# A change to a kernel

A Trainium2 kernel in Tile. Each change is traced through the code before it is run; then its result is given, and at the end why.

## The inputs

From the reference program:

~~~python
D_MODEL = 1024
BATCH = 1
SEQ = 512
DEPTH = 2
N_MIXERS = 4
HEAD_DIM = 64
ROPE_THETA = 500000.0
ROT_DIM = HEAD_DIM // 4
Q_BLOCK = 128
A_HEADS = 16
A_KV_HEADS = 4
A_WINDOW = 128
B_HEADS = 16
B_Q_RANK = 384
B_KV_RANK = 256
B_NOPE = 64
B_ROPE = 32
B_V = 64
C_HEADS = 16
C_KV_HEADS = 4
C_CMP_LEN = 32
C_CMP_STRIDE = 16
C_CMP_HIDDEN = 128
C_SEL_LEN = 64
C_N_SEL = 16
C_WINDOW = 512
D_HEADS = 8
D_SUB = 64
M_GROUPS = 4
M_PER_GROUP = 8
M_EXPERTS = M_GROUPS * M_PER_GROUP
M_TOPK = 2
M_HIDDEN = 512
LN_EPS = 1e-5
RMS_EPS = 1e-6
D_MIX = D_MODEL
N_GROUPS = 4
GROUP_WIDTH = D_MIX // N_GROUPS
N_HEADS_GROUP = GROUP_WIDTH // HEAD_DIM
CONF_KERNEL = 31
SHORT_KERNEL = 3
FFN_KERNEL = 3
D_FF = 2816
BLOCK_Q = 128
RET_CHUNK = 128
ROPE_BASE = 10000.0
NORM_EPS = 1e-6
N_IN_SLICES = 12
D_IN = N_IN_SLICES * GROUP_WIDTH
_drawn_inputs = setup_inputs
def setup_inputs(seed=0):
    out = dict(first_inputs(seed))
    for name, value in second_inputs(seed + 1).items():
        if name != "x":
            out[name + "_2"] = value
    return out
def setup_inputs(seed=0):
    import zlib
    import numpy as np
    out = dict(_drawn_inputs(seed))
    spreads = {}
    factors = {'b_q_norm': 7.01, 'b_kv_norm': 3.987, 'conf_dw_b_2': 2.848, 'conf_ln_b_2': 5.999}
    for name, (base, spread) in spreads.items():
        noise = np.random.default_rng([zlib.crc32(name.encode()), seed]).standard_normal(out[name].shape)
        drawn = base * np.exp(spread * noise) if base else spread * noise
        out[name] = jnp.asarray(drawn.astype(out[name].dtype))
    for name, factor in factors.items():
        out[name] = (out[name] * factor).astype(out[name].dtype)
    return out
~~~

## The kernel

This version passes the check below. Parts that the changes do not touch are left out, as marked.

~~~python
import math
from contextlib import ExitStack
import numpy as np
import concourse.bass as bass
import concourse.tile as tile
from concourse import mybir
from concourse.bass import ds
F32 = mybir.dt.float32
F32R = mybir.dt.float32r
BF16 = mybir.dt.bfloat16
I32 = mybir.dt.int32
U32 = mybir.dt.uint32
AF = mybir.ActivationFunctionType
ALU = mybir.AluOpType
AX = mybir.AxisListType.X
PSUM = bass.MemoryType.PSUM
T = 512
D = 1024
NT = 4
BIG = 1.0e30
LOW = -3.0e38
ALPHA = (2 * 2) ** 0.25
LN_EPS = 1e-5
RMS_EPS = 1e-6
NE = 32
CAP = 64
NB = 35
NWT = 17
# ... lines 29 to 35 stand in the diff
    pos = np.arange(T, dtype=f)
    def rope_table(inv):
        ang = (pos[:, None] * inv[None, :].astype(f)).astype(f).astype(np.float64)
        cos, sin = np.cos(ang).astype(f), np.sin(ang).astype(f)
        t = np.stack([np.concatenate([cos, cos], 1), np.concatenate([-sin, sin], 1)], 1)
        n = t.shape[2]
        return np.ascontiguousarray(t.reshape(NT, 128, 2, n).transpose(1, 0, 2, 3).reshape(128, NT * 2 * n))
    def inv_rope(rot):
        half = rot // 2
        return (f(1.0) / np.power(f(500000.0), np.arange(half, dtype=f) * f(2.0 / rot), dtype=f)).astype(f)
    c["t_rope_a"] = rope_table(inv_rope(16))
    c["t_rope_b"] = rope_table(inv_rope(32))
    c["t_rot"] = rope_table(np.power(f(10000.0), -np.arange(0, 64, 2, dtype=f) / f(64), dtype=f))
    i = np.arange(128)
    prev = np.where(i[None, :] > i[:, None], 0.0, -BIG).astype(f)
    tri = np.where(i[None, :] <= i[:, None], 0.0, -BIG).astype(f)
    stri = np.where(i[None, :] < i[:, None], 0.0, -BIG).astype(f)
    c["t_ident"] = np.eye(128, dtype=f)
    c["t_mask_a"] = np.concatenate([prev, tri], 1)
    c["t_mask_b"] = np.concatenate([np.zeros((128, 384), f), tri], 1)
    c["t_mask_s"] = np.concatenate([np.zeros((128, 384), f), stri], 1)
    c["t_upper"] = (i[:, None] < i[None, :]).astype(f)
    c["t_ones"] = np.ones((128, 128), f)
    c["t_iota"] = np.broadcast_to(np.arange(1, CAP + 1, dtype=f), (128, CAP)).copy()
    c["t_desc"] = np.broadcast_to(np.arange(8, 0, -1, dtype=f), (128, 8)).copy()
    c["t_blk"] = (i[:, None] // 64 == i[None, :] // 64).astype(f) / f(64)
    blk2 = np.zeros((128, 2), f)
    blk2[:64, 0] = 1.0 / 64
    blk2[64:, 1] = 1.0 / 64
    c["t_blk2"] = blk2
    x = np.arange(T)[None, :] - i[:, None]
    dec = []
    for h in range(4):
        lg = math.log1p(-2.0 ** (-5.0 - h))
        dec.append(np.where(x >= 0, np.exp(np.maximum(x, 0) * lg) * 0.125, 0.0))
    c["t_decay"] = np.stack(dec).astype(f)
    return c
class XT:
    def __init__(self, b, n):
        self.tiles = []
        self.grow(b, n)
    def grow(self, b, n):
        for i in range(0, n, 2):
            if n - i >= 2:
                self.tiles.append((b.bt([128, 2, T], F32R, "xh"), b.bt([128, 2, T], F32R, "xl")))
            else:
                t = b.bt([128, 2, T], F32R, "xhl")
                self.tiles.append((t[:, 0:1], t[:, 1:2]))
    def pair(self, k):
        return self.tiles[k // 2]
    def __getitem__(self, k):
        h, l = self.tiles[k // 2]
        return h[:, k % 2], l[:, k % 2]
class Build:
    def __init__(self, tc, I, out, ctx):
        self.tc, self.nc, self.I, self.out = tc, tc.nc, I, out
        nc = self.nc
        pool = lambda n, **k: ctx.enter_context(tc.tile_pool(name=n, bufs=1, **k))
        self.cst = pool("cst")
        self.bigp = pool("bigp")
        self.wtp = pool("wtp")
        self.smp = pool("smp")
        self.rt = pool("rt")
        self.psp = pool("psp", space=PSUM)
        ctx.enter_context(tc.manual_schedule())
        self.live = self.stream = self.n = 0
        self.queue, self.ready, self.taken = [], [], []
        self.prep_as = PREP["a"]
        self.h = [self.cst.tile([128, D], F32, name=f"h{c}") for c in range(NT)]
# ... lines 105 to 111 stand in the diff
            setattr(self, n, self.const("t_" + n, [128, w]))
        self.ident16 = self.cst.tile([128, 128], BF16, name="ident16")
        self.nc.vector.tensor_copy(self.ident16, self.ident)
    def const(self, name, shape):
        t = self.cst.tile(shape, F32, name=name)
        self.nc.sync.dma_start(t, self.I[name])
        return t
    def nm(self, p):
        self.n += 1
        return f"{p}{self.n}"
    def bt(self, shape, dt=F32, name="b"):
        self.live += 1
        assert self.live <= NB, "big slots"
        return self.bigp.tile(shape, dt, name=self.nm(name), tag="big", bufs=NB)
    def free(self, n=1):
        self.live -= n
        assert self.live >= 0
        self.pump()
    def wt(self, shape, dt=F32, name="w"):
        return self.wtp.tile(shape, dt, name=self.nm(name), tag="wt", bufs=NWT)
    def sm(self, cols, name="s"):
        if cols <= 16:
            return self.smp.tile([128, cols], F32, name=self.nm(name), tag="sm", bufs=40)
        return self.smp.tile([128, cols], F32, name=self.nm(name), tag="sml", bufs=8)
    def ps(self, shape, name="p", dt=F32):
        return self.psp.tile(shape, dt, name=self.nm(name), tag="ps", bufs=8)
    def push(self, specs, cap):
        self.queue.extend((sp, cap) for sp in specs)
        self.pump()
    def recap(self, cap):
        self.queue = [(sp, cap) for sp, _ in self.queue]
        self.pump()
    def pump(self):
        while self.queue:
            (parts, shape, split), cap = self.queue[0]
            cost = 2 if split else 1
            if self.live + cost + split > NB or self.stream + cost > cap:
                return
            self.queue.pop(0)
            self.live += cost
            self.stream += cost
            st = self.bigp.tile(shape, F32, name=self.nm("st"), tag="big", bufs=NB)
            for dst, src in parts:
                self.nc.sync.dma_start(dst(st), src)
# ... lines 156 to 161 stand in the diff
        lo = self.bigp.tile(shape, F32R, name=self.nm("lo"), tag="big", bufs=NB)
        nc.scalar.activation(hi, st, AF.Copy)
        (eng or nc.gpsimd).tensor_tensor(out=lo, in0=st, in1=hi.bitcast(F32), op=ALU.subtract)
        e[0], e[1] = (hi, lo), False
    def part(self, name):
        self.prep_as = PREP[name]
        self.recap(self.prep_as[3])
    def prep(self, n=None, age=None, look=None):
        d = self.prep_as
        n, age, look = (d[i] if x is None else x for i, x in enumerate((n, age, look)))
        for e in self.ready[:look]:
            if n and e[1] and e[3] >= age:
                self.split(e)
                n -= 1
            e[3] += 1
    def take(self):
        assert self.ready, (self.live, self.stream)
        if self.ready[0][1]:
            self.split(self.ready[0], self.nc.vector)
        t, _, cost, _ = self.ready.pop(0)
        self.taken.append(cost)
        return t
    def done(self):
        n = sum(self.taken)
        self.taken = []
        self.stream -= n
        self.free(n)
    def spec(self, ap, k0, nk, c0, n):
        src = ap[k0 * 128:(k0 + nk) * 128, c0:c0 + n].rearrange("(k p) c -> p k c", p=128)
        return ([(lambda t: t, src)], [128, nk, n], True)
    def spec_tm(self, ap, c0, n=512, ks=None):
        ks = list(range(ap.shape[0] // 128)) if ks is None else ks
        return [self.spec(ap, ks[i], min(2, len(ks) - i), c0, n) for i in range(0, len(ks), 2)]
    def mm3(self, p, ah, al, bh, bl, first, last):
        nc = self.nc
        nc.tensor.matmul(p, ah, bh, start=first, stop=False)
        nc.tensor.matmul(p, ah, bl, start=False, stop=False)
        nc.tensor.matmul(p, al, bh, start=False, stop=last)
    def tm_block(self, xT, order, consume, n=512, lag=None, late=False, hooks={}):
        ws = []
        while len(ws) < len(order):
            hi, lo = self.take()
            ws += [(hi[:, j], lo[:, j]) for j in range(hi.shape[1])]
        for t in range(NT):
            s = slice(t * 128, (t + 1) * 128)
            if lag == 0:
                self.flush(t)
            p = self.ps([128, 512])[:, :n]
            for i, k in enumerate(order):
                (xh, xl), (wh, wl) = xT[k], ws[i]
# ... lines 212 to 217 stand in the diff
                self.done()
            if not late:
                self.prep()
            consume(t, p)
            if late:
                self.prep(1)
            yield
    def tm_block_k(self, xT, order, consume, n=512):
        pp = [self.ps([128, 512])[:, :n] for _ in range(NT)]
        for i, k in enumerate(order):
            if i % 2 == 0:
                hi, lo = self.take()
            for t in range(NT):
                s = slice(t * 128, (t + 1) * 128)
                self.mm3(pp[t], xT[k][0][:, s], xT[k][1][:, s], hi[:, i % 2], lo[:, i % 2], i == 0, i == len(order) - 1)
            if i % 2 or i == len(order) - 1:
                self.done()
                self.prep()
                if i < len(order) - 1:
                    yield
        for t in range(NT):
            consume(t, pp[t])
        yield
    def fm(self, xT, consume):
        hi, lo = self.take()
        p = self.ps([128, T])
        for k in range(8):
            self.mm3(p, hi[:, k], lo[:, k], xT[k][0], xT[k][1], k == 0, k == 7)
        self.done()
        self.prep()
        consume(p)
    def split_to(self, *parts):
        for hi, _, src in parts:
            self.nc.scalar.activation(hi, src, AF.Copy)
        for hi, lo, src in parts:
            self.nc.vector.tensor_tensor(out=lo, in0=src, in1=hi.bitcast(F32), op=ALU.subtract)
    def rstd(self, var, eps, out=None):
        nc = self.nc
        n = var.shape[1]
        r = self.sm(n)
        nc.gpsimd.tensor_scalar(r, var, eps, None, op0=ALU.add)
        nc.gpsimd.tensor_tensor(r, r, self.mhalf.to_broadcast([128, n]), op=ALU.pow)
        return r
    def brow(self, *vs):
        t = self.bt([128, D], F32, "gb")
        n = 0
        for v in vs:
            w = v.shape[-1]
            self.nc.sync.dma_start(t[:, n:n + w], v.rearrange("(o d) -> o d", o=1).broadcast_to([128, w]))
            n += w
        return t
    def ln_half(self, c, j, st):
        self.nc.vector.bn_stats(st[:, 6 * j:6 * j + 6], self.h[c][:, 512 * j:512 * j + 512])
    def ln_chunk(self, c, gb, between=None, st=None):
        nc = self.nc
        h = self.h[c]
        if st is None:
            st = self.sm(12)
            self.ln_half(c, 0, st)
        self.ln_half(c, 1, st)
        mv = self.sm(2)
        nc.vector.bn_aggr(mv, st)
        r = self.rstd(mv[:, 1:2], LN_EPS)
        nc.vector.scalar_tensor_tensor(h, h, mv[:, 0:1], gb[0], op0=ALU.subtract, op1=ALU.mult)
        if between:
            between()
        for s in (slice(0, 512), slice(512, 1024)):
            nc.vector.scalar_tensor_tensor(h[:, s], h[:, s], r, gb[1][:, s], op0=ALU.mult, op1=ALU.add)
    def rstd2(self, ss, eps):
        nc = self.nc
        r = self.sm(1)
        nc.gpsimd.tensor_tensor(r, ss[:, 0:1], ss[:, 1:2], op=ALU.add)
        nc.gpsimd.tensor_scalar(r, r, 1.0 / D, eps, op0=ALU.mult, op1=ALU.add)
        nc.gpsimd.tensor_tensor(r, r, self.mhalf, op=ALU.pow)
        return r
    def ln_parts(self, c, gb, su):
        nc = self.nc
        h = [self.h[c][:, q * 512:(q + 1) * 512] for q in range(2)]
        nm, v = self.sm(1), self.sm(2)
        nc.vector.tensor_scalar(nm, su[:, 0:1], su[:, 1:2], -1.0 / D, op0=ALU.add, op1=ALU.mult)
        for q in range(2):
            nc.scalar.activation(self.junk, h[q], AF.Square, bias=nm, accum_out=v[:, q:q + 1])
        r = self.rstd2(v, LN_EPS)
        x = [self.wt([128, 512], F32, "lm") for _ in range(2)]
        yield
        for q in range(2):
            nc.vector.scalar_tensor_tensor(x[q], h[q], nm, gb[0][:, q * 512:(q + 1) * 512], op0=ALU.add, op1=ALU.mult)
        yield
        for q in range(2):
            nc.vector.scalar_tensor_tensor(h[q], x[q], r, gb[1][:, q * 512:(q + 1) * 512], op0=ALU.mult, op1=ALU.add)
        yield
    def t_chunk(self, srcs, c):
        nc = self.nc
        if self.xT is None:
            self.xT = XT(self, 8)
        xT = self.xT
        s = slice(c * 128, (c + 1) * 128)
        for j in range(2):
            p = self.ps([128, 4, 128])
            for k in range(4):
                nc.tensor.transpose(p[:, k], srcs[j][:, k * 128:(k + 1) * 128], self.ident)
# ... lines 319 to 324 stand in the diff
    def rope(self, x, tab, nh, half):
        nc = self.nc
        n = nh * half * 2
        tmp = self.sm(n) if n <= 128 else self.wt([128, n], F32, "rp")
        tmp = tmp.rearrange("p (h d) -> p h d", d=2 * half)
        cos = tab[:, 0:1, :].to_broadcast([128, nh, 2 * half])
        s0 = tab[:, 1:2, 0:half].to_broadcast([128, nh, half])
        s1 = tab[:, 1:2, half:2 * half].to_broadcast([128, nh, half])
        nc.vector.tensor_tensor(out=tmp[:, :, 0:half], in0=x[:, :, half:2 * half], in1=s0, op=ALU.mult)
        nc.vector.tensor_tensor(out=tmp[:, :, half:2 * half], in0=x[:, :, 0:half], in1=s1, op=ALU.mult)
        nc.vector.tensor_tensor(out=x, in0=x, in1=cos, op=ALU.mult)
        nc.vector.tensor_tensor(out=x, in0=x, in1=tmp, op=ALU.add)
    def step(self, n=1):
        for _ in range(n):
            next(self.bg, None)
    def weave(self, *gens):
        gens = list(gens)
        while gens:
            for g in list(gens):
                try:
                    next(g)
                except StopIteration:
                    gens.remove(g)
    def specs_a(self):
        w = self.I["a_w_in"][0]
        s = self.spec_tm(w, 1024) + self.spec_tm(w, 0) + self.spec_tm(w, 512)
        wo = self.I["a_w_o"][0]
        o = []
        for half in range(2):
            for gp in range(2):
                v = wo[gp * 512:(gp + 1) * 512, half * 512:(half + 1) * 512].rearrange("(q f d) c -> q d f c", q=2, f=4)
                for f in (0, 2):
                    o.append(([((lambda t, q=q: t[q * 64:(q + 1) * 64]), v[q][:, f:f + 2]) for q in range(2)], [128, 2, 512], True))
        return s, o
    def layer_a(self):
        nc, I = self.nc, self.I
        s, o = self.specs_a()
        x = I["x"][0]
        self.ident = self.const("t_ident", [128, 128])
        nc.sync.dma_start(self.h[0], x[0:128])
        self.push(s[:1], 20)
        for c in range(1, NT):
            nc.sync.dma_start(self.h[c], x[c * 128:(c + 1) * 128])
        self.push(s[1:4], 20)
        rt = self.sm(128)
        nc.sync.dma_start(rt, I["t_rope_a"])
        rt = rt.rearrange("p (a b c) -> p a b c", a=NT, b=2)
        self.push(s[4:], 16)
        mask = self.wt([128, 256], F32, "mask")
        nc.sync.dma_start(mask, I["t_mask_a"])
        sink = self.sm(16)
        nc.sync.dma_start(sink, I["a_sinks"][0:1].broadcast_to([128, 16]))
        self.push(o, 12)
        xT = self.xT = XT(self, 8)
        kv = [self.bt([128, 2, 512], F32, "kv") for _ in range(2)]
        qq = [[self.bt([128, 2, 512], F32, "q") for _ in range(2)] for _ in range(2)]
        def eat(dst, nh):
            def f(t, p):
                d = dst[t // 2][:, t % 2]
                nc.scalar.copy(d, p)
                self.rope(d[:, :nh * 64].rearrange("p (h d) -> p h d", d=64)[:, :, 0:16], rt[:, t], nh, 8)
            return f
        k8 = list(range(8))
        for c in range(NT):
            self.t_chunk([self.h[c][:, 0:512], self.h[c][:, 512:1024]], c)
            if c in (0, 3):
                self.prep(1, age=0)
        for _ in self.tm_block_k(xT, k8, eat(kv, 4)):
            pass
        self.late_consts()
        q0 = self.tm_block(xT, k8, eat(qq[0], 8))
        next(q0)
        kd = [self.bt([128, 2, 4, 2, 64], F32, "kd") for _ in range(2)]
        for t in range(NT):
            src = kv[t // 2][:, t % 2, 0:256].rearrange("p (g d) -> p g d", d=64)
            for j in range(2):
                nc.gpsimd.tensor_copy(kd[t // 2][:, t % 2, :, j], src)
        kTs = [self.bt([128, 2, T], F32, "kT") for _ in range(2)]
        kT = [kTs[g // 2][:, g % 2] for g in range(4)]
        qT = []
# ... lines 405 to 467 left out
        def N_(u):
            nm, es, sums = st.pop(u)
# ... lines 470 to 479 left out
        def PT_(u):
            PT[u] = []
            nkb = width(u) // 128
            for gi in range(2):
                for kb in range(nkb):
# ... lines 485 to 489 left out
                    PT[u].append(y)
# ... lines 491 to 503 left out
        def O_(u):
            q, b = u // 4, u % 4
            po = out.pop(u)
# ... lines 507 to 545 left out
    def proj_ln(self, oT, gb, side, at, nfree):
        nc = self.nc
        st = [self.sm(12) for _ in range(NT)]
        def eat(half):
            def f(t, p):
                hc = self.h[t][:, half * 512:(half + 1) * 512]
                nc.vector.scalar_tensor_tensor(hc, hc, ALPHA, p, op0=ALU.mult, op1=ALU.add)
                if half:
                    self.ln_chunk(t, gb, st=st[t])
                    self.after(t)
# ... lines 556 to 566 left out
        self.recap(NB)
# ... lines 568 to 570 left out
    def specs_moe(self, l):
        g, u, d = self.I["moe_w_gate"][l], self.I["moe_w_up"][l], self.I["moe_w_down"][l]
        s = []
        for p in range(NE // 2):
            for w in (g, u):
                for k in (0, 2, 4, 6):
                    for e in (2 * p, 2 * p + 1):
                        s.append(([(lambda t: t, w[e].rearrange("(p k) c -> p k c", k=8)[:, k:k + 2])], [128, 2, 512], False))
            for k in range(4):
                for e in (2 * p, 2 * p + 1):
                    s.append(([(lambda t: t, d[e].rearrange("(p k) c -> p k c", k=4)[:, k:k + 1])], [128, 1, 1024], False))
# ... lines 582 to 594 left out
    def moe_x(self, c):
        nc = self.nc
        xs = self.xr[c] = []
        for j in range(2):
# ... lines 599 to 604 left out
            xs.append(x)
    def moe_logits(self, c):
        nc = self.nc
        xs = self.xr.pop(c)
# ... lines 609 to 611 left out
    def moe_route(self, c):
        nc, g = self.nc, self.rg
        pl = self.pl.pop(c)
# ... lines 615 to 707 left out
    def moe_onehot(self, st):
        nc = self.nc
        P = st["P"] = self.wt([128, NT, 2 * CAP], F32R, "P")
# ... lines 711 to 751 left out
    def moe_xT(self, st):
        nc = self.nc
        st["xT"] = []
        for kh in range(2):
# ... lines 756 to 760 left out
            st["xT"].append(x)
# ... lines 762 to 788 left out
    def moe_down(self, st, take):
# ... lines 790 to 799 left out
        for j in range(2):
# ... lines 801 to 803 left out
            st["y"].append((yh, yl))
# ... lines 805 to 895 left out
    def moe_overflow(self, l):
        nc, tc, I = self.nc, self.tc, self.I
        x = self.bigp.tile([128, 1024], F32, name=self.nm("Rx"), tag="big", bufs=NB)
# ... lines 899 to 901 left out
        with tc.If(most > CAP):
            nc.vector.tensor_copy(R, self.R)
            nc.vector.tensor_copy(Wt, self.Wt)
            with tc.For_i(0, (T - 1) // CAP, 1):
                nc.vector.tensor_scalar(R, R, float(-CAP), None, op0=ALU.add)
                with tc.For_i(0, NE // 2, 1) as p:
# ... lines 908 to 918 left out
                    dy = [self.bigp.tile([128, 1024], F32, name=self.nm("dy"), tag="big", bufs=NB) for _ in range(2)]
                    def take():
                        src, shape = next(it)
                        dy.append(dy.pop(0))
# ... lines 923 to 941 left out
    def specs_b(self):
# ... lines 943 to 946 left out
        for i in range(4):
# ... lines 948 to 951 left out
            g.append((parts, [128, 2, 2, 4, 64], True))
        o = self.spec_tm(I["b_w_o"][0], 0) + self.spec_tm(I["b_w_o"][0], 512)
        return a, g, o
    def start_b(self):
# ... lines 956 to 1009 left out
        for t in range(NT):
            rest.append(down(t))
# ... lines 1012 to 1018 left out
    def layer_b(self):
# ... lines 1020 to 1025 left out
        self.prep_as = PREP["b"]
# ... lines 1027 to 1052 left out
        def k_step(u, ws):
            if u % 2 == 0:
                ws.append(self.take())
# ... lines 1056 to 1095 left out
        def T_(u):
            qT[u] = []
            for i in range(2):
# ... lines 1099 to 1104 left out
                qT[u].append(x[:m])
# ... lines 1106 to 1108 left out
        def blocks(big, small, i):
            return [big[:, 896:1024], small[:, 256 * i:256 * i + 256], big[:, 512:896], big[:, 0:512]]
        def S_(u):
# ... lines 1112 to 1115 left out
            for i in range(2):
                big = self.bt([128, D], F32, "P")
                p2, p3 = self.ps([128, 512]), self.ps([128, 512])
                src = [p2[:, 384:512], p1[:, 256 * i:256 * i + 256], p2[:, 0:384], p3]
                dst = blocks(big, small, i)
# ... lines 1121 to 1130 left out
                P[u].append(dst)
# ... lines 1132 to 1147 left out
        def PT_(u):
            PT[u] = self.transpose_causal(P.pop(u))
            self.free(2)
        def PV_(u):
            po = self.causal_pv(PT.pop(u), lambda kb, i: V[u // 2][:, kb, 2 * (u % 2) + i])
# ... lines 1153 to 1187 left out
                yield
                PV_(u)
            self.free(2)
            yield
        gb = [self.brow(I["ln_g"][1, 0]), self.brow(I["ln_b"][1, 0])]
        self.proj_ln(oT, gb, attend(), {6: 2, 7: 1}, 0)
        self.free(8)
    def load_mix_params(self, l):
        I = self.I
        raw = self.wt([128, 256], F32, "raw")
        n = 0
        for name in ("conf_dw_w", "conf_dw_b", "conf_ln_g", "conf_ln_b", "ret_norm_g", "sc_conv_w"):
            v = I[name + "_2"][l]
            v = v if len(v.shape) == 2 else v.rearrange("(r c) -> r c", r=1)
            self.nc.sync.dma_start(raw[n:n + v.shape[0]], v)
            n += v.shape[0]
        self.raw = raw
    def load_ffn_params(self, l):
        raw = self.wt([128, 3, 128], F32, "raw")
        self.nc.sync.dma_start(raw[:44], self.I["ffn_conv_w_2"][l].rearrange("r (n p) -> n r p", p=128))
        self.raw = raw
    def columns(self, n, blocks, tag):
        nc = self.nc
        raw = self.raw if blocks == 3 else self.raw.rearrange("p (m c) -> p m c", m=blocks)
        p = self.ps([128, blocks, n])
        for m in range(blocks):
            nc.tensor.transpose(p[:, m], raw[:n, m], self.ident[:n, :n])
        t = self.rt.tile([128, blocks, n], F32, name=self.nm("cp"), tag=tag, bufs=2)
        nc.vector.tensor_copy(t, p)
        return t
    def spec_fm(self, ap, c0):
        return ([(lambda t: t, ap[:, c0:c0 + 128].rearrange("(k p) c -> p k c", p=128))], [128, 8, 128], True)
    MIX_ORDER = (2, 3, 4, 5, 0, 1, 6, 7)
    def specs_mix(self, l):
        w, wo = self.I["w_in_2"][l], self.I["w_out_2"][l]
        fm = lambda *cs: [self.spec_fm(w, c * 128) for c in cs]
        a = fm(2, 3, 0, 1)
        tm = lambda s: [self.spec(w, k, 4, s * 256, 256) for k in (0, 4)]
        b = fm(4, 6, 5, 7) + tm(4) + tm(5) + tm(6) + tm(7) + fm(20, 21, 22, 23, 16, 17, 18, 19)
        o = self.spec_tm(wo, 0, ks=self.MIX_ORDER) + self.spec_tm(wo, 512, ks=self.MIX_ORDER)
        return a, b, o
    def pre_start(self, c):
        nc = self.nc
        x = [self.wt([128, 512], F32, "xn") for _ in range(2)]
        ss = self.sm(2)
        hs = [self.h[c][:, q * 512:(q + 1) * 512] for q in range(2)]
        for q in range(2):
            nc.scalar.activation(self.junk, hs[q], AF.Square, accum_out=ss[:, q:q + 1])
        def parts():
            r = self.rstd2(ss, RMS_EPS)
            yield
            for q in range(2):
                nc.vector.scalar_tensor_tensor(x[q], hs[q], r, self.gp[:, q * 512:(q + 1) * 512], op0=ALU.mult, op1=ALU.mult)
            if c == NT - 1:
                self.free(1)
            self.later(c, lambda: self.t_chunk(x, c))
        self.pre_q = parts()
    def pre_finish(self, n=2):
        for _ in range(n):
            next(self.pre_q, None)
    def post_half(self, g, src, c, ss):
        nc = self.nc
        sg = self.wt([128, 512], F32, "sg")
        nc.scalar.activation(self.junk, src, AF.Square, accum_out=ss[:, 0:1])
        nc.vector.tensor_tensor(out=sg, in0=src, in1=g[:, 0:512], op=ALU.mult)
        return sg
    def post_norm(self, g, src, c, ss, sg):
        nc = self.nc
        x = self.wt([128, 512], F32, "pn")
        nc.scalar.activation(self.junk, src, AF.Square, accum_out=ss[:, 1:2])
        nc.vector.tensor_tensor(out=x, in0=src, in1=g[:, 512:1024], op=ALU.mult)
        nc.vector.tensor_scalar(ss[:, 2:3], ss[:, 0:1], ss[:, 1:2], 1.0 / D, op0=ALU.add, op1=ALU.mult)
        r = self.rstd(ss[:, 2:3], RMS_EPS)
        self.pre_finish(1)
        for s, y in ((slice(0, 512), sg), (slice(512, 1024), x)):
            nc.vector.scalar_tensor_tensor(self.h[c][:, s], y, r, self.h[c][:, s], op0=ALU.mult, op1=ALU.add)
    def fm_split(self, n, consume):
        ws = [self.take() for _ in range(n)]
        pp = [self.ps([128, T]) for _ in range(n)]
        for s in (slice(0, 256), slice(256, 512)):
# ... lines 1268 to 1275 stand in the diff
                    if i == n - 1:
                        self.done()
                    self.prep()
                    consume(i, p)
    def rope_to(self, dst, src, tab, nh, half):
        nc = self.nc
        n = nh * half * 2
        tmp = self.wt([128, n], F32, "rp").rearrange("p (h d) -> p h d", d=2 * half)
        nc.vector.tensor_tensor(out=tmp[:, :, 0:half], in0=src[:, :, half:2 * half], in1=tab[:, 1:2, 0:half].to_broadcast([128, nh, half]), op=ALU.mult)
        nc.vector.tensor_tensor(out=tmp[:, :, half:2 * half], in0=src[:, :, 0:half], in1=tab[:, 1:2, half:2 * half].to_broadcast([128, nh, half]), op=ALU.mult)
        nc.vector.tensor_tensor(out=dst, in0=src, in1=tab[:, 0:1, :].to_broadcast([128, nh, 2 * half]), op=ALU.mult)
        nc.gpsimd.tensor_tensor(out=dst, in0=dst, in1=tmp, op=ALU.add)
    def mix(self, l):
        nc, I = self.nc, self.I
        mask = self.wt([128, 512], F32, "smask")
        nc.sync.dma_start(mask, I["t_mask_s"])
        rot = self.wt([128, NT, 2, 64], F32, "rot")
        nc.sync.dma_start(rot.rearrange("p a b c -> p (a b c)"), I["t_rot"])
        pm = self.columns(38, 2, "cpm")
        nc.vector.tensor_scalar(pm[:, :, 0:31], pm[:, :, 0:31], 0.5, None, op0=ALU.mult)
        conv, scw = pm[:, :, 0:31], pm[:, :, 35:38]
        mT = XT(self, 0)
        mT.tiles = [None] * 4
        def put(k, hi_src, lo_eng=None):
            if mT.tiles[k // 2] is None:
                mT.tiles[k // 2] = (self.bt([128, 2, T], F32R, "mh"), self.bt([128, 2, T], F32R, "ml"))
            hi, lo = mT[k]
            nc.scalar.activation(hi, hi_src, AF.Copy)
            (lo_eng or nc.vector).tensor_tensor(out=lo, in0=hi_src, in1=hi.bitcast(F32), op=ALU.subtract)
        acc, cin = [], []
        def eat_c(i, p):
            if i < 2:
                x = self.wt([128, T], F32, "ci")
                nc.scalar.activation(x, p, AF.Tanh, scale=0.5)
                cin.append(x)
            else:
                x = cin[i - 2]
                nc.vector.scalar_tensor_tensor(x, x, 1.0, p, op0=ALU.add, op1=ALU.mult)
        def taps():
            for m in range(2):
                a, x = self.wt([128, T], F32, "acc"), cin[m]
                acc.append(a)
                nc.vector.tensor_scalar(a, x, conv[:, m, 30:31], pm[:, m, 31:32], op0=ALU.mult, op1=ALU.add)
                yield
                for s in range(1, 31):
                    nc.vector.scalar_tensor_tensor(a[:, s:], x[:, :T - s], conv[:, m, 30 - s:31 - s], a[:, s:], op0=ALU.mult, op1=ALU.add)
                    yield
        self.part("mix")
        self.fm_split(4, eat_c)
        xT = self.xT
        self.bg = taps()
        sqk = [self.bt([128, 2, T], F32, "sqk") for _ in range(2)]
        vs = self.bt([128, NT, 256], F32, "vs")
        rqt = [self.bt([128, NT, 256], F32, "rqt")]
        def sb(j):
            qT, kT = sqk[j][:, 0], sqk[j][:, 1]
            zs, zb, us, ms = self.wt([128, 2, 256], F32, "z"), [], self.wt([128, 2, 256], F32, "u"), self.wt([128, 2, 256], F32, "m")
            pp = [[self.ps([128, 512]) for _ in range(3)] for _ in range(2)]
            src = [[p[1][:, 384:512], p[2][:, 0:256], p[1][:, 0:384], p[0]] for p in pp]
            for b in (3, 2, 0, 1):
                for i in range(2):
                    r = slice(i * 64, (i + 1) * 64)
                    nc.tensor.matmul(src[i][b], qT[r, b * 128:(b + 1) * 128], kT[r, :(b + 1) * 128], start=True, stop=True)
            part = lambda big, small, i: [big[:, 896:1024], small[:, i], big[:, 512:896], big[:, 0:512]]
            z, u, m = [], [], []
            for i in range(2):
                zb.append(self.bt([128, D], F32, "z"))
                z.append(part(zb[i], zs, i))
            for i in range(2):
                for b in (3, 2, 0):
                    nc.vector.tensor_tensor(out=z[i][b], in0=src[i][b], in1=mask[:, 384 - b * 128:], op=ALU.add)
            for i in range(2):
                nc.vector.tensor_tensor(out=z[i][1], in0=src[i][1], in1=mask[:, 256:], op=ALU.add)
            yield
            ub = [self.bt([128, D], F32, "u") for _ in range(2)]
            mb = [self.bt([128, D], F32, "m") for _ in range(2)]
            if j == 0:
                nc.scalar.preload_act_table_set("natural_log_exp_and_others")
            for zz, uu, mm in ((zb[0], ub[0], mb[0]), (zb[1], ub[1], mb[1]), (zs, us, ms)):
                nc.scalar.activation(uu, zz, AF.Abs)
# ... lines 1356 to 1388 left out
        S = [sb(0), sb(1)]
# ... lines 1390 to 1392 left out
        def blocks():
# ... lines 1394 to 1396 left out
            rqt.append(self.bt([128, NT, 256], F32, "rqt"))
            yield from self.tm_block(xT, k8, eat_r(rqt[1]), 256)
            vr.append(self.bt([128, NT, 256], F32, "vr"))
# ... lines 1400 to 1439 left out
        def ret(j):
# ... lines 1441 to 1448 left out
            S = []
            for i in range(2):
                big = self.bt([128, D], F32, "S")
                S.append([big[:, 0:512], big[:, 512:896], small[:, i], big[:, 896:1024]])
# ... lines 1453 to 1466 left out
            oc.append(o)
# ... lines 1468 to 1487 left out
        def sc_c(p):
            c = self.wt([128, T], F32, "c")
            nc.scalar.copy(c, p)
            cs.append(c)
        def sc_h(p):
# ... lines 1493 to 1499 left out
            ys.append(y)
        def r_g(p):
            sg = self.wt([128, T], F32, "rsg")
            nc.scalar.activation(sg, p, AF.Silu)
            sgs.append(sg)
        def sc_b(m):
            def f(p):
                nc.vector.tensor_tensor(out=ys[m], in0=ys[m], in1=p, op=ALU.mult)
                put(6 + m, ys[m])
            return f
        def conf():
            self.step(100)
            p = self.ps([128, T])
            for m in range(2):
                nc.tensor.matmul(p, self.ones, acc[m], start=(m == 0), stop=(m == 1))
            sqs = []
            for m in range(2):
                nc.vector.scalar_tensor_tensor(acc[m], p, -1.0 / 256, acc[m], op0=ALU.mult, op1=ALU.add)
                sq = self.wt([128, T], F32, "sq")
                nc.scalar.activation(sq, acc[m], AF.Square)
                sqs.append(sq)
            yield
            var = self.ps([128, NT])
            for t in range(NT):
                for m in range(2):
                    nc.tensor.matmul(var[:, t:t + 1], sqs[m][:, t * 128:(t + 1) * 128], self.ones[:, 0:1], start=(m == 0), stop=(m == 1))
            v4 = self.sm(NT)
            nc.vector.tensor_scalar(v4, var, 1.0 / 256, None, op0=ALU.mult)
            rs = self.rstd(v4, RMS_EPS)
            yield
            p = self.ps([128, T])
            for t in range(NT):
                nc.tensor.matmul(p[:, t * 128:(t + 1) * 128], rs[:, t:t + 1].to_broadcast([128, 128]), self.ident, start=True, stop=True)
            for m in range(2):
                nc.vector.tensor_tensor(out=acc[m], in0=acc[m], in1=p, op=ALU.mult)
                nc.scalar.activation(acc[m], acc[m], AF.Silu, bias=pm[:, m, 33:34], scale=pm[:, m, 32:33])
                put(m, acc[m])
            yield
        R = [ret(0), ret(1)]
        tr_r(0)
        self.fm(xT, sc_c)
        tr_r(1)
        next(R[0])
        self.free(2)
        self.fm(xT, sc_c)
        next(R[0])
        self.fm(xT, sc_h)
        next(R[0])
        next(R[1])
        self.fm(xT, sc_h)
        next(R[0])
        next(R[1])
        self.fm(xT, r_g)
        next(R[1])
        c = conf()
        next(c)
        self.fm(xT, r_g)
        next(R[1])
        e = ret_end()
        next(e)
        next(c)
        self.fm(xT, sc_b(0))
        next(c)
        next(e)
        self.fm(xT, sc_b(1))
        next(e)
        self.free(8 + 3)
        self.load_ffn_params(l)
        self.part("mixout")
        self.out_norm(mT, self.MIX_ORDER, I["norm_mix_post_2"][l])
        self.free(8)
    def out_norm(self, xT, order, g, parts=None):
        nc = self.nc
        gpost = self.brow(g)
        self.gp = self.brow(self.pre) if self.pre is not None else None
        sg, sss = [], []
        def add(half, t, p):
            if parts is None:
                return p
            x = parts[half][t // 2][:, t % 2]
            nc.vector.tensor_tensor(out=x, in0=x, in1=p, op=ALU.add)
            return x
        def eat0(t, p):
            sss.append(self.sm(3))
            sg.append(self.post_half(gpost, add(0, t, p), t, sss[t]))
# ... lines 1585 to 1593 stand in the diff
            self.free(2)
        for _ in self.tm_block(xT, order, eat1, lag=3, late=True):
            pass
        self.free(1 if parts is None else 3)
    def transpose_causal(self, P):
        nc = self.nc
        PT = [[None] * 4, [None] * 4]
        both = None
        for i in range(2):
            for kbs in ((0,), (1, 3), (2,)):
                if kbs == (2,) and i:
                    p, x, o = both
                else:
                    p, x, o = self.ps([128, 512]), self.wt([128, 512], F32, "PT"), 0
                for kb in kbs:
                    n = (NT - kb) * 128
                    for b in range(kb, NT):
                        nc.tensor.transpose(p[:, o + (b - kb) * 128:o + (b - kb + 1) * 128], P[i][b][:, kb * 128:(kb + 1) * 128], self.ident)
                    PT[i][kb] = x[:, o:o + n]
                    o += n
                if kbs == (2,) and i == 0:
                    both = p, x, o
                    continue
                (nc.scalar.copy if (kbs[0] + i) % 2 else nc.vector.tensor_copy)(x[:, :o], p[:, :o])
        return PT
    def causal_pv(self, PT, v):
        po = self.ps([128, T])
        for kb in range(NT):
            for i in range(2):
                self.nc.tensor.matmul(po[i * 64:(i + 1) * 64, kb * 128:], v(kb, i), PT[i][kb], start=(kb == 0), stop=(kb == NT - 1))
        return po
    def specs_ffn(self, l):
        I = self.I
        u, d = I["ffn_up_2"][l], I["ffn_down_2"][l]
        up = lambda i: [self.spec_fm(u, i * 128), self.spec_fm(u, FF + i * 128)]
        dn = lambda ks: self.spec_tm(d, 0, ks=ks) + self.spec_tm(d, 512, ks=ks)
        a = sum((up(i) for i in range(FP)), []) + dn(list(range(FP)))
        b = sum((up(i) for i in range(FP, 22)), [])
        return a, b, dn(list(range(FP, 22)))
    def ffn(self, l):
        nc, I = self.nc, self.I
        cw = self.columns(44, 3, "cpf")
        aT = {}
        cc = []
        def eat(m):
            def g(p):
                y = self.wt([128, T], F32, "cv")
                nc.scalar.activation(y, p, AF.Copy, scale=cw[:, 2, m:m + 1])
                for s in (1, 2):
                    nc.vector.scalar_tensor_tensor(y[:, s:], p[:, :T - s], cw[:, 2 - s, m:m + 1], y[:, s:], op0=ALU.mult, op1=ALU.add)
                cc.append(y)
                if m < 22:
                    nc.scalar.activation(y, y, AF.Silu)
                    return
                a, b = cc[-2:]
                cc.clear()
                nc.gpsimd.tensor_tensor(out=a, in0=a, in1=b, op=ALU.mult)
                t = self.bt([128, 2, T], F32R, "a")
                aT[m - 22] = t[:, 0], t[:, 1]
                self.split_to((t[:, 0], t[:, 1], a))
            return g
        self.part("ffn")
        self.fm_split(4, lambda i, p: eat(22 * (i % 2) + i // 2)(p))
        for i in range(2, FP):
            self.fm(self.xT, eat(i))
            self.fm(self.xT, eat(22 + i))
        f = [[self.bt([128, 2, 512], F32, "f") for _ in range(2)] for _ in range(2)]
        def put(half):
            def g(t, p):
                nc.scalar.copy(f[half][t // 2][:, t % 2], p)
            return g
        for half in range(2):
            for _ in self.tm_block_k(aT, list(range(FP)), put(half)):
                pass
        self.free(FP)
        for i in range(FP, 22):
            self.fm(self.xT, eat(i))
            self.fm(self.xT, eat(22 + i))
        self.free(8)
        self.part("ffnout")
# ... lines 1674 to 1677 left out
    def run(self):
# ... lines 1679 to 1694 left out
        for l in range(2):
            self.after = to_moe(l)
# ... lines 1697 to 1716 left out
            def last(c, su):
# ... lines 1718 to 1723 left out
                def B(k):
                    next(lns[k])
                    if l:
                        self.pre_start(k)
                        self.pre_finish(1)
                        self.pq[k] = self.pre_q
# ... lines 1730 to 1768 left out
                if c == NT - 1:
                    self.pre_q = iter(())
                    self.free(2)
            self.moe_main(l, before, last)
        for l in range(2):
            a, b, o = self.specs_ffn(l)
            self.after = to_next
            self.pre = I["norm_ffn_pre_2"][l]
            self.push(a + b, 8)
            self.push(o, 8)
            self.mix(l)
            if l == 0:
                self.pre = I["norm_mix_pre_2"][1]
                a, b, o = self.specs_mix(1)
                self.push(a + b + o, 8)
            else:
                self.pre = None
                self.after = lambda c: nc.sync.dma_start(self.out[0, c * 128:(c + 1) * 128], self.h[c])
            self.ffn(l)
# ... lines 1788 to 1807 left out
~~~

## The check

Each version is built for the chip and then run in the instruction-level simulator with its race detector on. The run must end, and the outputs must be finite and agree with the reference within bounds. A version can fail by a data race, a semaphore race, a deadlock, NaN or inf, wrong values, a read of memory that it has not written, or a refusal by the build. The simulator fills memory that was never written with NaN and refuses most reads of bytes that still belong to an earlier tile. Tile gives a tile its slot at its first write; tiles of one tag take their slots in the order in which the code first writes them, while other ready work may be reordered; a deadlock over slots is found when the kernel is built.

## Change 1, to the kernel above

~~~diff
--- before.py
+++ after.py
@@ -29,7 +29,8 @@
 OVERFLOW = True
 FF = 2816
 FP = 14
-PREP = {"a": (2, 1, 4, 8), "b": (2, 1, 4, 8), "mix": (1, 0, 4, 12), "mixout": (1, 0, 4, 16), "ffn": (2, 1, 4, 8), "ffnout": (1, 0, 4, 14)}
+PREP = {"a": (1, 0, 5, 8), "b": (1, 0, 3, 8), "mix": (2, 1, 5, 12), "mixout": (1, 0, 4, 14), "ffn": (1, 1, 8, 8), "ffnout": (2, 0, 6, 12)}
+FL = 2
 def host_constants():
     c = {}
     f = np.float32
@@ -105,7 +106,7 @@
         self.mhalf = self.cst.tile([128, 1], F32, name="mhalf")
         self.junk = self.cst.tile([128, 512], BF16, name="junk")
         nc.vector.memset(self.mhalf, -0.5)
-        self.tq, self.pre_q = [], iter(())
+        self.tq, self.pre_q, self.deferred = [], iter(()), []
         self.bg = iter(())
     def late_consts(self):
         for n, w in (("ones", 128), ("iota", CAP), ("desc", 8), ("upper", 128), ("blk", 128), ("blk2", 2)):
@@ -156,6 +157,7 @@
             self.ready.append([st, split, cost, 0])
     def split(self, e, eng=None):
         nc = self.nc
+        assert self.live < NB, "big slots"
         st, _, _, _ = e
         shape = list(st.shape)
         hi = self.bigp.tile(shape, F32R, name=self.nm("hi"), tag="big", bufs=NB)
@@ -212,6 +214,7 @@
                 self.mm3(p, xh[:, s], xl[:, s], wh, wl, i == 0, i == len(order) - 1)
                 if i == len(order) - 3 and lag is not None:
                     self.flush(t + 1 - lag)
+                    self.run_deferred()
                 for f in hooks.get((t, i), ()):
                     f()
             if t == NT - 1:
@@ -319,6 +322,9 @@
             self.split_to(*((*(x[:, :, s] for x in xT.pair(4 * j + k)), p[:, k:k + 2]) for k in (0, 2)))
     def later(self, c, fn):
         self.tq.append((c, fn))
+    def run_deferred(self):
+        while self.deferred:
+            self.deferred.pop(0)()
     def flush(self, upto=NT):
         while self.tq and self.tq[0][0] <= upto:
             self.tq.pop(0)[1]()
@@ -1268,8 +1274,9 @@
             self.flush(1 if s.start == 0 else 3)
             xT = self.xT
             for i, ((hi, lo), p) in enumerate(zip(ws, pp)):
-                if i == 2 and s.start == 0:
+                if i == FL and s.start == 0:
                     self.flush(2)
+                    self.run_deferred()
                 for k in range(8):
                     self.mm3(p[:, s], hi[:, k], lo[:, k], xT[k][0][:, s], xT[k][1][:, s], k == 0, k == 7)
                 if s.start:
@@ -1585,9 +1592,14 @@
         def eat1(t, p):
             self.pre_finish(1)
             self.post_norm(gpost, add(1, t, p), t, sss[t], sg[t])
-            self.after(t)
-            if t == NT - 1:
-                self.pre_finish()
+            if self.pre is None:
+                self.after(t)
+                return
+            def go(after=self.after):
+                after(t)
+                if t == NT - 1:
+                    self.pre_finish()
+            self.deferred.append(go)
         for _ in self.tm_block_k(xT, order, eat0):
             pass
         if parts is not None:
~~~

### Trace

1. Hunks in order.
 - `PREP`: new (n, age, look, cap) tuples. They alter when `big` tiles are split and how many stream slots are allowed. `FL = 2` is a new name.
 - `__init__` adds `self.deferred = []`.
 - `split` gains `assert self.live < NB`.
 - `tm_block` calls `run_deferred()` after `flush(t + 1 - lag)`.
 - `run_deferred` pops and calls closures.
 - `fm_split`: `i == 2` becomes `i == FL`, with `run_deferred()` after `flush(2)`.
 - `eat1`: `after(t)` moves into a closure `go`, unless `self.pre is None`.

2. `FL` and names. `FL` is module level and equals 2, so the `fm_split` branch is taken on the same trip as before. `deferred` is set in `__init__` before any method that reads it. `go(after=self.after)` binds the callable when `eat1` runs, and `t` is a parameter of that `eat1` call, so each closure keeps its own chunk. No late binding remains on these two.

3. Is a deferred chunk started before it is needed? `out_norm` runs `tm_block(..., lag=3, late=True)`. Both orders printed have 8 entries (`MIX_ORDER`, and FP..21 = 14..21), so `i == len(order) - 3` is i = 5.
 - t=0: flush(-2), list empty; `eat1(0)` queues go0.
 - t=1: at i=5 flush(-1), then go0 calls `after(0)`; `eat1(1)` runs `pre_finish(1)` (the `rstd2` part) and `post_norm` runs a second, which makes x and calls `later(0, ...)`.
 - t=2: flush(0) transposes chunk 0, go1 starts chunk 1; `eat1(2)` finishes it.
 - t=3: flush(1) transposes chunk 1, go2 starts chunk 2; `eat1(3)` finishes it and queues go3.

 If `after` leads to `pre_start`, the generator is replaced only after its predecessor took its two steps. The body of `to_next` is left out.

4. The last chunk: who runs go3? Nothing in `tm_block` after t=3 does. The next block is `ffn` or `mix(1)`, each starting its matmuls with `fm_split(4, ...)`.
 - There `flush(1)` finds nothing at or below 1 and the first two weights use columns 0:256, chunks 0 and 1, already transposed.
 - At i=2, `flush(2)` transposes chunk 2, then go3 runs `after(3)` and `pre_finish()` with n=2: the first `next` makes r, the second makes x, frees `gp` and calls `later(3, ...)`.
 - At s.start=256, `flush(3)` transposes chunk 3 before any matmul reads columns 384:512.

 So every xT column is written before it is read in code order, and Tile orders the engines on those tiles.

5. Does anything change under go3 in the meantime? `self.h[3]` is finished by `post_norm` in `eat1(3)`, and nothing printed between that and `fm_split` writes it. `self.gp` is reassigned only in the next `out_norm`. `run` sets `self.pre` and `self.after` between `mix` and `ffn`; `after` was captured, `pre` was tested earlier, and `pre_start` reads `self.gp`, not `self.pre`. Whether `to_next` reads `self.pre` cannot be seen. In the final `ffn(1)`, `pre` is None, so the output DMA is issued at once and no closure is stranded.

6. `gp`'s slot. It was freed inside `eat1(3)`; now it is freed in `fm_split`. The counter `live` still includes it until the last read, so `pump` cannot hand the space out early.
 - In `out_norm` after mix, the printed holdings are mT 8, gpost and gp 2, XT 8, stream up to 14: 32 of 35 (the old cap of 16 gave 34).
 - After ffn: a tiles 8, remaining f tiles 2 after `self.free(2)`, two rows, XT 8, stream up to 12: 32 (formerly 34).
 - At the next `fm_split`: XT 8, gp 1, stream 8 or 12.

 Keeping one more row costs nothing near 35.

7. `wt` slots, 17. Does the later `xn` pair of chunk 3 cross other holders? At go3 in mix(1) the pair of chunk 2 has just been read by `flush(2)`; mask, rot and possibly raw remain. `cin` tiles are first written at s.start=256, after `flush(3)`. In ffn no `cv` tile exists yet. During `tm_block`, the go call comes after the flush that frees an earlier pair, so the count does not rise. This is well below 17.

8. PSUM in `fm_split`: four `pp` tiles, of which two have been written at i=2, plus two per `t_chunk`. At s.start=256 four are held and `t_chunk(3)` adds two: six of eight banks. go3 itself allocates no PSUM tile. Bank sharing: each tile is `[128, 512]` fp32 or equal, one 2 KiB bank, and Tile does not overlap live tiles in a bank, so the collision the Trainium skill's PSUM page describes has no partner in another live tile here.

9. Engine legality. No new instruction kind is added; ScalarE Square, GpSimd `pow` on SBUF and VectorE multiplies are those of `pre_start`, with all operands in SBUF. The queue shift puts chunk 3's Square behind later ScalarE work, and Tile still emits its waits. `junk` is written by ScalarE alone and never read in printed code.

10. The new assert and PREP. A split holds st, hi and lo together while `live` counts two, so one spare slot is wanted; the assert demands `live <= 34`. `pump` demands `live + cost + split <= NB`, which leaves that spare at push time, but a later `bt` may fill it. Could some split meet live 35?
 - In layer A: stream 16, XT 8, kv 2, q 4 make 30 before the k block; each `done` frees 2 and may take 2 back. kd adds 2 and kTs 2: 34, still legal. The following frees and `bt` calls (lines 405 to 467) are left out.
 - In mix the cap stays 12 as before; the bt calls there are partly left out.

 The smaller caps in mixout and ffnout lower the load. Earlier splitting uses slots already counted in `live` and the one spare that the assert demands, so it cannot exceed NB where the assert holds. No printed line reaches 35 at a split.

11. `prep` semantics: age 0 permits splitting at the first visit, and Tile makes the split wait for the staging DMA. look 8 beyond `len(self.ready)` is a harmless slice. An entry not prepared is split in `take`.

12. Weighing. The riskiest new access is chunk 3's normalisation, now run inside the following `fm_split`; it is closed by `self.run_deferred()` standing ahead of `self.flush(3)` on the second half. What remains open is the assert against unseen `bt` calls and the unseen body of `to_next`. The forecast is that the check is passed; a build-time assertion would be the likeliest failure.

Verdict before the run: it passes the check (chance of passing: 82 in 100).

### Result

The version passed the check.

## Why change 1 passed

A near version read memory that it had not written, or went out of bounds:

~~~text
RuntimeError: Attempt to read data for sbuf tensor xh3892_18313 (id: 2684) accessed memory that's potentially conflicting with
  - st3833_17971 (line 154, 
~~~

From that version to this one:

~~~diff
--- before.py
+++ after.py
@@ -158,4 +158,5 @@
     def split(self, e, eng=None):
         nc = self.nc
+        assert self.live < NB, "big slots"
         st, _, _, _ = e
         shape = list(st.shape)
@@ -1595,6 +1596,6 @@
                 self.after(t)
                 return
-            def go():
-                self.after(t)
+            def go(after=self.after):
+                after(t)
                 if t == NT - 1:
                     self.pre_finish()
~~~

The riskiest point is the queued work for chunk 3 of the last mixing layer. `eat1` queues it in `out_norm`, but it runs only in the next `fm_split`, at `if i == FL and s.start == 0:`. Between the two, `run` executes, for `l == 1`, `self.pre = None` and `self.after = lambda c: nc.sync.dma_start(...)`, then calls `self.ffn(l)`. The line `def go(after=self.after):` takes the callback while `eat1` runs, when it is still `to_next`, so chunk 3 is normalised and queued before `self.flush(3)`, ahead of the matmuls over columns 256:512.

The near version had `def go():` with `self.after(t)`, looked up late. In `ffn(1)` it finds the output DMA instead. Chunk 3 then gets no `pre_start`, `pre_finish` finds nothing left to do and `flush(3)` nothing to run, so columns 384:512 of `xT` are not written. The message fits: a read of `xh3892_18313`, whose name begins with the prefix `XT` uses, meets bytes that still belong to the staging tile `st3833_17971`. That this `xh` is the one of `ffn(1)` is likely; the message does not name the reader. The body of `to_next` is left out.

The deciding rule comes from the code, as Python name lookup: a default argument is evaluated at definition, an attribute when the call runs.

On a chip. No chip run of this version is shown, and a pass in the simulator leaves that open.

The trace in hindsight. Steps 2 and 5 decided it: "binds the callable when `eat1` runs", and "`after` was captured" against the reassignment in `run`.

Step 6 has one false number: "XT 8, gp 1, stream 8 or 12". Caps only stop new pushes, and mixout recaps the queue to 14, so up to 14 may stand when `ffn` starts: 8 + 1 + 14 = 23, still far below 35. Its sums of 32 and 34 hold on recount.

Step 10's "No printed line reaches 35 at a split" rests partly on left-out lines and was not summed for mix; the pass settles that the new assert did not fire. Steps 3 and 5 lean on the unseen `to_next`. Step 7's count is partly a guess; that the kernel was built settles only that there was no deadlock over its slots.

To carry over. When work is moved into a closure that runs in a later phase, check each attribute it reads against every assignment between queueing and running, in the last loop trip above all, and bind the value at queueing time where it is reassigned and the work needs the value it had then.
